# A change to a kernel

A Trainium2 kernel in Tile. Each change is traced through the code before it is run; then its result is given, and at the end why.

## The inputs

From the reference program:

~~~python
D_MODEL = 1024
BATCH = 1
SEQ = 512
DEPTH = 1
CTX_LEN = 256
GRID_W = 64
CHUNK = 128
ROWS_PER_CHUNK = CHUNK // GRID_W
EPS = 1e-6
SSD_HEAD_DIM = 64
SSD_HEADS = D_MODEL // SSD_HEAD_DIM
SSD_WIDTH = SSD_HEADS * SSD_HEAD_DIM
SSD_GROUPS = 4
SSD_STATE = 128
SSD_CONV = 3
DT_MIN = 0.001
DT_MAX = 0.1
GN = SSD_GROUPS * SSD_STATE
N_XBC = SSD_WIDTH + 2 * GN
N_SCAN = N_XBC + 2 * SSD_HEADS
MLP_WIDTH = D_MODEL
MLP_GROUP_DIM = 128
MLP_GROUPS = MLP_WIDTH // MLP_GROUP_DIM
N_IN = N_SCAN + SSD_WIDTH + 2 * MLP_WIDTH + 2 * D_MODEL
N_EXPERTS = 16
EXPERT_FF = D_MODEL
CAPACITY_FACTOR = 2
kernel_name = 'hybrid_ssd_gmlp_ecmoe_dit_prefix'
_first_inputs = setup_inputs
_narrow_inputs = setup_inputs
~~~

The reference program's inputs, by name, type and shape:

~~~text
x: float32 [1, 512, 1024]
c: float32 [1, 1024]
ctx: float32 [1, 256, 1024]
c_ctx: float32 [1024]
ada_w: float32 [1, 1024, 6144]
ada_b: float32 [1, 6144]
norm1_w: float32 [1, 1024]
norm2_w: float32 [1, 1024]
w_in: float32 [1, 1024, 7200]
conv_w: float32 [1, 3, 2048]
conv_b: float32 [1, 2048]
dt_bias: float32 [1, 2, 16]
a_log: float32 [1, 2, 16]
d_skip: float32 [1, 16]
ssd_norm_w: float32 [1, 1024]
sgu_ln_w: float32 [1, 1024]
sgu_ln_b: float32 [1, 1024]
w_s: float32 [1, 8, 128, 128]
b_s: float32 [1, 8, 128]
w_pa: float32 [1, 1024, 1024]
w_pb: float32 [1, 1024, 1024]
w_o: float32 [1, 1024, 1024]
router_w: float32 [1, 1024, 16]
w_gate: float32 [1, 16, 1024, 1024]
w_up: float32 [1, 16, 1024, 1024]
w_down: float32 [1, 16, 1024, 1024]
final_norm_w: float32 [1024]
~~~

## The kernel

This version passes the check below. Parts that the changes do not touch are left out, as marked.

~~~python
from contextlib import ExitStack, nullcontext
import concourse.bass as bass
import concourse.tile as tile
from concourse import mybir
from concourse._compat import with_exitstack
F32 = mybir.dt.float32
F32R = mybir.dt.float32r
BF = mybir.dt.bfloat16
I32 = mybir.dt.int32
I16 = mybir.dt.int16
AF = mybir.ActivationFunctionType
OP = mybir.AluOpType
PSUM = bass.MemoryType.PSUM
DRAM = bass.MemoryType.DRAM
EPS = 1e-6
GELU_C = 0.7978845608028654
GELU_K = 0.044715
NT = 4
NK = 8
NG = 4
NE = 16
NF = 7
NW = 6
AHEAD = 3
SEGB, RBB, EB, GQB = 2, 2, 2, 1
LAST = ((0, 512, 4), (512, 896, 4), (896, 1024, 4))
ONACT = (1, 3)
@with_exitstack
def tile_backbone(
    ctx: ExitStack,
    tc: tile.TileContext,
    x, c, ctx_tok, c_ctx, ada_w, ada_b, norm1_w, norm2_w, w_in, conv_w, conv_b, dt_bias, a_log,
    d_skip, ssd_norm_w, sgu_ln_w, sgu_ln_b, w_s, b_s, w_pa, w_pb, w_o, router_w,
    w_gate, w_up, w_down, final_norm_w, out,
):
    nc = tc.nc
    V, S, G, T = nc.vector, nc.scalar, nc.gpsimd, nc.tensor
    load = nc.sync.dma_start
    def dram(t, off, ap):
        return bass.AP(tensor=t.tensor, offset=t.offset + off, ap=ap)
    def row_bc(t, off=0, n=1024):
        return dram(t, off, [[0, 128], [1, n]])
    xr, outr = x.rearrange("b s d -> (b s) d"), out.rearrange("b s d -> (b s) d")
    cr = ctx_tok.rearrange("b s d -> (b s) d")
    W = w_in.rearrange("l k n -> (l k) n")
    ADA = ada_w.rearrange("l k n -> (l k) n")
    con = ctx.enter_context(tc.tile_pool(name="con", bufs=1))
    wp = ctx.enter_context(tc.tile_pool(name="wp", bufs=2))
    big = ctx.enter_context(tc.tile_pool(name="big", bufs=2))
    es_s = ExitStack()
    sp = es_s.enter_context(tc.tile_pool(name="sp", bufs=2))
    drp = ctx.enter_context(tc.tile_pool(name="drp", bufs=1, space=DRAM))
    es_mid, es_hl, es_xm, es_xmc = ExitStack(), ExitStack(), ExitStack(), ExitStack()
    mid = es_mid.enter_context(tc.tile_pool(name="mid", bufs=1, side="right"))
    hl = es_hl.enter_context(tc.tile_pool(name="hl", bufs=2, side="right"))
    xmp = es_xm.enter_context(tc.tile_pool(name="xmp", bufs=1, side="right"))
    xcp = es_xmc.enter_context(tc.tile_pool(name="xcp", bufs=1, side="right"))
    def wtile():
        return wp.tile([128, 2048], F32, name="w")
    def split(hi, lo, src, lo_eng=None):
        S.copy(hi, src)
        (lo_eng or V).tensor_sub(lo, src, hi.bitcast(F32))
    def wsplit(hi, lo, src, lo_eng=None):
        with tc.high_priority():
            split(hi, lo, src, lo_eng)
    jp = sp.tile([128, 128], I32, bufs=1)
    G.iota(jp, pattern=[[1, 128]], base=0, channel_multiplier=-1)
    ident = con.tile([128, 128], F32)
    V.tensor_scalar(ident, jp, 0.0, None, op0=OP.is_equal)
    vr = sp.tile([128, 128], F32, bufs=1)
    def rows(r0, t, off, n, way=nc.gpsimd):
        way.dma_start(vr[r0:r0 + n, :], dram(t, off, [[128, n], [1, 128]]))
    rows(0, c, 0, 8, nc.scalar)
    rows(8, c_ctx, 0, 8, nc.scalar)
    rows(16, norm1_w, 0, 8, nc.scalar)
    rows(24, ada_b, 0, 16, nc.scalar)
    xt = big.tile([128, NT, 1024], F32, name="F")
    for t in range(NT):
        load(xt[:, t, :], xr[t * 128:(t + 1) * 128, :])
    rows(40, conv_w, 0, 48)
    rows(88, conv_b, 0, 16)
# ... lines 82 to 84 left out
    CW, CB, SNW, LNW, LNB = 40, 88, 104, 112, 120
    le = sp.tile([128, 128], F32, bufs=1)
    ge = sp.tile([128, 128], F32, bufs=1)
    lt = sp.tile([128, 128], F32, bufs=1)
    gt = sp.tile([128, 128], F32, bufs=1)
    ones = mid.tile([128, 128], F32)
    identr = mid.tile([128, 128], F32R)
    V.tensor_scalar(le, jp, 0.0, None, op0=OP.is_ge)
    V.tensor_scalar(ge, jp, 0.0, None, op0=OP.is_le)
    V.tensor_scalar(gt, jp, 0.0, None, op0=OP.is_lt)
    V.tensor_scalar(lt, jp, 0.0, None, op0=OP.is_gt)
    V.tensor_scalar(identr, jp, 0.0, None, op0=OP.is_equal)
    G.memset(ones, 1.0)
    jm = sp.tile([128, 32], I32, bufs=1)
    G.iota(jm, pattern=[[1, 32]], base=128, channel_multiplier=-1)
    V.tensor_scalar(jm, jm, 31, None, op0=OP.bitwise_and)
    sel32 = con.tile([128, 32], F32)
    V.tensor_scalar(sel32, jm, 0.0, None, op0=OP.is_equal)
    i16 = con.tile([16, 16], BF)
    V.tensor_scalar(i16, jm[:16, :16], 0.0, None, op0=OP.is_equal)
    alog = sp.tile([128, 32], F32, bufs=1)
    nc.gpsimd.dma_start(alog, row_bc(a_log, 0, 32))
    dtb = sp.tile([128, 1], F32, bufs=1)
    G.memset(dtb, 0.0)
    nc.gpsimd.dma_start(dtb[0:32, :], dram(dt_bias, 0, [[1, 32], [1, 1]]))
    dsk = sp.tile([128, NK], F32, bufs=1)
    for s in range(2):
        nc.gpsimd.dma_start(dsk[64 * s:64 * s + 64, :], dram(d_skip, s, [[0, 64], [2, NK]]))
    def rsqrt(o, v, scr, n):
        a, y = scr
        V.tensor_scalar(a.bitcast(I32), v.bitcast(I32), 1, None, op0=OP.logical_shift_right)
        V.tensor_scalar(y.bitcast(I32), a.bitcast(I32), -1.0, float(0x5F3759DF), op0=OP.mult, op1=OP.add)
        V.tensor_mul(a, y, y)
        V.tensor_mul(a, a, v)
        V.scalar_tensor_tensor(a, a, -10.0 / 3, a, op0=OP.add, op1=OP.mult)
        V.scalar_tensor_tensor(y, a, 5.0, y, op0=OP.add, op1=OP.mult)
        V.tensor_mul(a, y, y)
        V.scalar_tensor_tensor(a, a, -0.5 * 0.375 ** 3, v, op0=OP.mult, op1=OP.mult)
        V.scalar_tensor_tensor(o, a, 1.5 * 0.375, y, op0=OP.add, op1=OP.mult)
    def conv(pl, pc, m, dl, dc):
        w0, w1, w2 = (hv[:, CW + 16 * k + m:CW + 16 * k + m + 1] for k in range(3))
        b = hv[:, CB + m:CB + m + 1]
        for p, k, d in ((pl, 512, dl), (pc, 256, dc)):
            if p is None:
                continue
            tm = sp.tile([128, 512], F32, name="tm")[:, :k]
            S.activation(tm, p, AF.Identity, bias=b, scale=w1)
            V.scalar_tensor_tensor(tm[:, 1:k], p[:, 0:k - 1], w0, tm[:, 1:k], op0=OP.mult, op1=OP.add)
            V.scalar_tensor_tensor(tm[:, 0:k - 1], p[:, 1:k], w2, tm[:, 0:k - 1], op0=OP.mult, op1=OP.add)
            S.activation(d, tm, AF.Tanh)
            V.scalar_tensor_tensor(d, d, 1.0, tm, op0=OP.add, op1=OP.mult)
    es_p = ExitStack()
    ps = es_p.enter_context(tc.tile_pool(name="ps", bufs=4, space=PSUM))
    def acc():
        return ps.tile([128, 512], F32, name="acc")
    def aux():
        return ps.tile([128, 512], F32, name="aux")
    with tc.tile_pool(name="st", bufs=2) as st:
        vc = mid.tile([128, 128], F32)
        hv = sp.tile([128, 128], F32, bufs=1)
        pv = aux()
        T.transpose(pv[:, :40], vr[:40, :], ident[:40, :40])
        V.tensor_copy(vc[:, :40], pv[:, :40])
        V.tensor_scalar(hv[:, :40], vc[:, :40], 0.5, None, op0=OP.mult)
        adc = sp.tile([128, NK], F32, bufs=1)
        V.tensor_scalar(adc, vc[:, 32:40], 1.0, None, op0=OP.add)
        scp = mid.tile([128, NK, 32], F32)
        V.memset(scp, 0.0)
        th = st.tile([128, 16], F32)
        S.activation(th, hv[:, 0:16], AF.Tanh)
        for s in range(2):
            V.scalar_tensor_tensor(scp[:, :, s], th[:, 8 * s:8 * s + 8], 1.0, hv[:, 8 * s:8 * s + 8],
                                   op0=OP.add, op1=OP.mult)
        aw, wr = {}, {}
        def load_ada(kt):
            aw[kt] = wtile() if kt % 2 else st.tile([128, 2048], F32, name="aw", bufs=1)
            a4 = aw[kt].rearrange("p (k s j) -> p k s j", k=NK, s=2)
            for s in range(2):
                load(a4[:, :, s, :], dram(ADA, s * 1024 + kt * 128, [[6144, 128], [6144 * 128, NK], [1, 128]]))
        def load_g0(kt):
            wr[kt] = st.tile([128, 512], F32, name="w0", bufs=AHEAD)
            r = slice(kt * 128, kt * 128 + 128)
            load(wr[kt][:, 0:256], W[r, 0:256])
            load(wr[kt][:, 256:384], W[r, 1024:1152])
            load(wr[kt][:, 384:512], W[r, 1536:1664])
        ct = st.tile([128, 4096], F32, bufs=1)
        load_ada(0)
        load_g0(0)
        for t in range(2):
            load(ct[:, t * 1024:(t + 1) * 1024], cr[t * 128:(t + 1) * 128, :])
        for kt in range(1, AHEAD):
            load_ada(kt)
            load_g0(kt)
        ss = st.tile([128, 6], F32)
        rr = st.tile([128, 6], F32)
        sc1 = st.tile([128, 6], F32)
        sc2 = st.tile([128, 6], F32)
        toks = [xt[:, t, :] for t in range(NT)] + [ct[:, t * 1024:(t + 1) * 1024] for t in range(2)]
        junk = st.tile([128, 1024], BF, bufs=1)
        for grp in ((0, 4), (4, 6)):
            sl = slice(*grp)
            for t in range(*grp):
                S.activation(junk, toks[t], AF.Square, accum_out=ss[:, t:t + 1])
            V.tensor_scalar(ss[:, sl], ss[:, sl], 1.0 / 1024, EPS, op0=OP.mult, op1=OP.add)
            rsqrt(rr[:, sl], ss[:, sl], (sc1[:, sl], sc2[:, sl]), 0)
            for t in range(*grp):
                if t in ONACT:
                    S.activation(toks[t], toks[t], AF.Copy, scale=rr[:, t:t + 1])
                else:
                    V.tensor_scalar(toks[t], toks[t], rr[:, t:t + 1], None, op0=OP.mult)
        mod = sp.tile([128, NK, 4], F32, bufs=1)
        def gemv(kt):
            a3 = aw[kt].rearrange("p (k n) -> p k n", k=NK)
            p = aux()
            for kk in range(NK):
                q = kk % 4
                T.matmul(p[32 * q:32 * q + 32, :256], scp[:, kk, :], a3[:, kk, :], start=kk < 4, stop=kk >= 4)
            ar = st.tile([128, 256], F32, name="ar")
            V.tensor_copy(ar, p[:, :256])
            p = aux()
            for s in range(2):
                T.matmul(p[:, 2 * s:2 * s + 2], ar[:, s * 128:(s + 1) * 128], sel32[:, 0:2], start=True, stop=True)
            V.tensor_scalar(mod[:, kt, 0:2], p[:, 0:2], vc[:, 24 + kt:25 + kt], None, op0=OP.add)
            V.tensor_scalar(mod[:, kt, 2:4], p[:, 2:4], adc[:, kt:kt + 1], vc[:, 16 + kt:17 + kt],
                            op0=OP.add, op1=OP.mult)
            if kt + AHEAD < NK:
                load_ada(kt + AHEAD)
        gemv(0)
        xT = big.tile([128, NK, 512], F32, name="F")
        cT = ct[:, 2048:].rearrange("p (k t) -> p k t", k=NK)
        for kt in range(NK):
            p = aux()
            for t in range(NT):
                T.transpose(p[:, t * 128:(t + 1) * 128], xt[:, t, kt * 128:(kt + 1) * 128], ident)
            S.copy(xT[:, kt, :], p)
        for k2 in range(NK // 2):
            p = aux()
            for j in range(2):
                for t in range(2):
                    T.transpose(p[:, (2 * j + t) * 128:(2 * j + t + 1) * 128],
                                ct[:, t * 1024 + (2 * k2 + j) * 128:t * 1024 + (2 * k2 + j + 1) * 128], ident)
            V.tensor_copy(cT[:, 2 * k2:2 * k2 + 2, :], p)
        xmh = xmp.tile([128, NK, 512], F32R, name="xmh")
        xml = xmp.tile([128, NK, 512], F32R, name="xml")
        xch = xcp.tile([128, NK, 256], F32R)
        xcl = xcp.tile([128, NK, 256], F32R)
        acc0 = [acc() for _ in range(4)]
        accc = [aux() for _ in range(2)]
        cslot = [accc[0][:, 0:256], accc[1][:, 0:256], accc[0][:, 256:512]]
        def modulate(kt):
            if kt + AHEAD < NK:
                load_g0(kt + AHEAD)
            wh = hl.tile([128, 1024], F32R, name="wh")[:, :512]
            wl = hl.tile([128, 1024], F32R, name="wl")[:, :512]
            split(wh, wl, wr[kt])
            V.tensor_scalar(xT[:, kt, :], xT[:, kt, :], mod[:, kt, 2:3], mod[:, kt, 0:1], op0=OP.mult, op1=OP.add)
            split(xmh[:, kt, :], xml[:, kt, :], xT[:, kt, :])
            V.tensor_scalar(cT[:, kt, :], cT[:, kt, :], mod[:, kt, 3:4], mod[:, kt, 1:2], op0=OP.mult, op1=OP.add)
            split(xch[:, kt, :], xcl[:, kt, :], cT[:, kt, :])
            return wh, wl
        def project0(kt, wh, wl):
            st_, sp_ = kt == 0, kt == NK - 1
            for b in range(4):
                bs = slice(b * 128, (b + 1) * 128)
                T.matmul(acc0[b], wh[:, bs], xmh[:, kt, :], start=st_, stop=False)
                T.matmul(acc0[b], wh[:, bs], xml[:, kt, :], start=False, stop=False)
                T.matmul(acc0[b], wl[:, bs], xmh[:, kt, :], start=False, stop=sp_)
            for b in range(3):
                bs = slice(b * 128, (b + 1) * 128)
                first = st_ and b < 2
                T.matmul(cslot[b], wh[:, bs], xch[:, kt, :], start=first, stop=False, skip_group_check=True)
                T.matmul(cslot[b], wh[:, bs], xcl[:, kt, :], start=False, stop=False, skip_group_check=True)
                T.matmul(cslot[b], wl[:, bs], xch[:, kt, :], start=False, stop=sp_, skip_group_check=True)
        pv = aux()
        T.transpose(pv[:, :128], vr, ident)
        V.tensor_copy(vc[:, 40:], pv[:, 40:128])
        V.tensor_scalar(hv[:, 40:], vc[:, 40:], 0.5, None, op0=OP.mult)
        gemv(1)
        nxt = modulate(0)
        for kt in range(NK):
            cur = nxt
            if kt + 2 < NK:
                gemv(kt + 2)
            if kt + 1 < NK:
                nxt = modulate(kt + 1)
            project0(kt, *cur)
        y = big.tile([128, NK, 512], F32, name="F")
        grp = {}
        def new_group(g):
            grp[g] = dict(
                BT=sp.tile([128, 512], F32, name="BT"), CT=sp.tile([128, 512], F32, name="CT"),
                xk=sp.tile([128, NT, 256], F32, name="xk"), bk=sp.tile([128, NT, 128], F32, name="bk"),
                xck=sp.tile([128, 2, 256], F32, name="xck"), bck=sp.tile([128, 2, 128], F32, name="bck"))
            return grp[g]
        def to_tokens(src, csrc, dst, cdst):
            p = aux()
            for t in range(NT):
                T.transpose(p[:, t * 128:(t + 1) * 128], src[:, t * 128:(t + 1) * 128], ident)
            S.copy(dst, p.rearrange("p (t n) -> p t n", t=NT))
            p = aux()
            for t in range(2):
                T.transpose(p[:, t * 128:(t + 1) * 128], csrc[:, t * 128:(t + 1) * 128], ident)
            V.tensor_copy(cdst, p[:, :256].rearrange("p (t n) -> p t n", t=2))
        def finish(g, kind, pl, pc):
            d = grp[g]
            m = (2 * g, 2 * g + 1, 8 + g, 12 + g)[kind]
            dl = (y[:, 2 * g, :], y[:, 2 * g + 1, :], d["BT"], d["CT"])[kind]
            cx = sp.tile([128, 256], F32, name="cx") if kind < 3 else None
            conv(pl, pc, m, dl, cx)
            if kind < 2:
                cs = slice(kind * 128, kind * 128 + 128)
                to_tokens(dl, cx, d["xk"][:, :, cs], d["xck"][:, :, cs])
            elif kind == 2:
                to_tokens(dl, cx, d["bk"], d["bck"])
        new_group(0)
        for b in range(4):
            finish(0, b, acc0[b], cslot[b] if b < 3 else None)
    es_d = ExitStack()
    sd = es_d.enter_context(tc.tile_pool(name="sd", bufs=2))
    def hl_tile(a, b):
        return [hl.tile([128, 1024], F32R, name=n)[:, :a * b].rearrange("p (a b) -> p a b", a=a) for n in ("wh", "wl")]
    def block(p, wh, wl, rh, rl):
        for kt in range(NK):
            T.matmul(p, wh[:, kt, :], rh[:, kt, :], start=kt == 0, stop=False)
            T.matmul(p, wh[:, kt, :], rl[:, kt, :], start=False, stop=False)
            T.matmul(p, wl[:, kt, :], rh[:, kt, :], start=False, stop=kt == NK - 1)
    def w_cols(src, c0, n):
        return dram(src, c0, [[src.shape[1], 128], [128 * src.shape[1], NK], [1, n]])
    scr = sd.tile([128, 2, 512], F32, name="seg", bufs=SEGB).rearrange("p a b -> p (a b)")
    dtw = scr[:, :256].rearrange("p (k n) -> p k n", k=NK)
    load(dtw, w_cols(W, 2048, 32))
    scr = sd.tile([128, 2, 512], F32, name="seg", bufs=SEGB).rearrange("p a b -> p (a b)")
    dth = scr[:, :768]
    for o, n, parts in ((0, 512, (xT,)), (512, 256, (xch.bitcast(F32), xcl.bitcast(F32)))):
        p = acc()[:, :n]
        ops = [(k, a) for k in (0, 4) for a in parts]
        for i, (k, a) in enumerate(ops):
            for q in range(4):
                T.matmul(p[32 * q:32 * q + 32, :], dtw[:, k + q, :], a[:, k + q, :],
                         start=i == 0, stop=i == len(ops) - 1)
        V.tensor_scalar(dth[:, o:o + n], p, dtb[:, 0:1], None, op0=OP.add)
    p = aux()
    for t in range(6):
        T.matmul(p[:, 32 * t:32 * t + 32], dth[:, 128 * t:128 * t + 128], sel32, start=True, stop=True)
    dt = sp.tile([128, 6, 32], F32, bufs=1)
    dA = sp.tile([128, 6, 32], F32, bufs=1)
    w2 = sp.tile([128, 6, 32], F32, bufs=1)
    cd = sp.tile([128, 6, 32], F32, bufs=1)
    cum = sp.tile([128, NT, 32], F32, bufs=1)
    scr = sd.tile([128, 2, 512], F32, name="seg", bufs=SEGB).rearrange("p a b -> p (a b)")
# ... lines 335 to 337 left out
    S.activation(db, db, AF.Exp, scale=-1.0)
    V.tensor_scalar(dc, db, 2.0, None, op0=OP.add)
# ... lines 340 to 345 left out
    V.scalar_tensor_tensor(de, de, 1.0, db, op0=OP.add, op1=OP.mult)
    V.tensor_scalar(da, da, 0.0, None, op0=OP.max)
    V.scalar_tensor_tensor(dt.rearrange("p t h -> p (t h)"), de, 2.0, da, op0=OP.mult, op1=OP.add)
    S.activation(alog, alog, AF.Exp)
    V.scalar_tensor_tensor(dA, dt, -1.0, alog[:, None, :].to_broadcast([128, 6, 32]), op0=OP.mult, op1=OP.mult)
    p = aux()
    pc3 = p[:, 0:128].rearrange("p (t h) -> p t h", h=32)
    pe3 = p[:, 128:320].rearrange("p (t h) -> p t h", h=32)
    for s, (cu, en) in enumerate(((le, gt), (ge, lt))):
        h = slice(16 * s, 16 * s + 16)
        T.matmul(pc3[:, :, h], cu, dA[:, 0:NT, h], start=True, stop=True)
        T.matmul(pe3[:, :, h], en, dA[:, :, h], start=True, stop=True)
    T.matmul(p[:, 320:512], ones, dA.rearrange("p t h -> p (t h)"), start=True, stop=True)
    V.tensor_copy(cum, pc3)
    S.activation(w2, pe3, AF.Exp)
    V.tensor_mul(w2, w2, dt)
    S.activation(cd, p[:, 320:512].rearrange("p (t h) -> p t h", h=32), AF.Exp)
    p = aux()
    for t in range(NT):
        T.transpose(p[:32, 128 * t:128 * t + 128], cum[:, t, :], ident)
    scr = sd.tile([128, 2, 512], F32, name="seg", bufs=SEGB)
    V.tensor_scalar(scr[:32, 0, :], p[:32, :], -1.0, None, op0=OP.mult)
    cumd = drp.tile([32, 512], F32)
    load(cumd, scr[:32, 0, :])
    def cum_rows(m):
        rf = sd.tile([128, 2, 512], F32, name="seg", bufs=SEGB)
        rb = sd.tile([128, 2, 512], F32, name="rb", bufs=RBB)
        for r, h in ((rf, 2 * m), (rb, 2 * m + 16)):
            a = cumd[h:h + 2, :]
            load(r, bass.AP(tensor=a.tensor, offset=a.offset, ap=[[0, 128], [512, 2], [1, 512]]))
        E = []
        for s in range(2):
            e = sd.tile([128, 512], F32, name=f"E{s}", bufs=EB)
            for hh in range(2):
                h = 16 * s + 2 * m + hh
                load(e[64 * hh:64 * hh + 64, :], cumd[h:h + 1, :].to_broadcast([64, 512]))
            E.append(e)
        return rf, rb, E
    nxt_rows = cum_rows(0)
    def bc4(a, n):
        return a[:, :, :, None].to_broadcast([128, a.shape[1], 4, n])
    def ssd_group(g):
        nonlocal nxt_rows
        d = grp[g]
        cb = aux()
        for t in range(NT):
            ts_ = slice(t * 128, t * 128 + 128)
            T.matmul(cb[:, ts_], d["BT"][:, ts_], d["CT"][:, ts_], start=True, stop=True)
        H = []
        for s in range(2):
            hs = slice(16 * s + 4 * g, 16 * s + 4 * g + 4)
            xw = sd.tile([128, NT, 256], F32, name="xw")
            G.tensor_mul(xw[:, 0:2].rearrange("p t (h q) -> p t h q", h=4),
                         d["xck"].rearrange("p t (h q) -> p t h q", h=4), bc4(w2[:, 4:6, hs], 64))
            p = aux().rearrange("p (t n) -> p t n", t=2)
            for t in range(2):
                T.matmul(p[:, t, :], d["bck"][:, t, :], xw[:, t, :], start=True, stop=True)
            hin = sd.tile([128, NT, 256], F32, name="hin")
            H.append(hin)
            def cdb(t):
                return cd[:, t, hs, None].to_broadcast([128, 4, 64])
            def h4(a):
                return a.rearrange("p (h q) -> p h q", h=4)
            i0, o0 = (0, 1) if s == 0 else (1, 0)
            first = 0 if s == 0 else 3
            V.tensor_mul(h4(hin[:, first, :]), h4(p[:, i0, :]), cdb(4 + o0))
            V.tensor_add(hin[:, first, :], hin[:, first, :], p[:, o0, :])
            xw = sd.tile([128, NT, 256], F32, name="xw")
            t0 = 0 if s == 0 else 1
            G.tensor_mul(xw[:, 0:3].rearrange("p t (h q) -> p t h q", h=4),
                         d["xk"][:, t0:t0 + 3].rearrange("p t (h q) -> p t h q", h=4), bc4(w2[:, t0:t0 + 3, hs], 64))
            order = (0, 1, 2) if s == 0 else (3, 2, 1)
            p = None
            for k, t in enumerate(order):
                if k != 1:
                    p = aux().rearrange("p (t n) -> p t n", t=2)
                j = k % 2 if k < 2 else 0
                T.matmul(p[:, k % 2, :], d["bk"][:, t, :], xw[:, t - t0, :], start=True, stop=True)
                if k == 0:
                    continue
                for kk in ((0, 1) if k == 1 else (2,)):
                    tt = order[kk]
                    nx = tt + 1 if s == 0 else tt - 1
                    V.tensor_mul(h4(hin[:, nx, :]), h4(hin[:, tt, :]), cdb(tt))
                    V.tensor_add(hin[:, nx, :], hin[:, nx, :], p[:, kk % 2, :])
            yield
        cbm = []
        for s, mask in enumerate((le, ge)):
            q = sd.tile([128, 512], F32, name=f"cb{s}", bufs=1)
            V.tensor_mul(q.rearrange("p (t i) -> p t i", t=NT), cb.rearrange("p (t i) -> p t i", t=NT),
                         mask[:, None, :].to_broadcast([128, NT, 128]))
            cbm.append(q)
        for b in range(2):
# ... lines 439 to 442 left out
            gq = sd.tile([128, 2, 512], F32, name="gq", bufs=GQB)
            for hh in range(2):
                h = 2 * m + hh
                for t in range(NT):
                    ts_ = slice(t * 128, t * 128 + 128)
                    a, q = seg[:, hh, ts_], gq[:, hh, ts_]
                    S.activation(a, a, AF.Identity, bias=cum[:, t, h:h + 1])
# ... lines 450 to 456 left out
            yield
            py = aux()
            for t in range(NT):
                ts_ = slice(t * 128, t * 128 + 128)
                for hh in range(2):
                    q = slice(64 * (2 * b + hh), 64 * (2 * b + hh) + 64)
                    T.matmul(py[64 * hh:64 * hh + 64, ts_], d["xk"][:, t, q], seg[:, hh, ts_], start=True, stop=True)
            V.scalar_tensor_tensor(y[:, m, :], y[:, m, :], dsk[:, m:m + 1], py, op0=OP.mult, op1=OP.add)
            for s in range(2):
                e = E[s]
                S.activation(e, e, AF.Exp, scale=-1.0)
                po = aux()
                for t in range(NT):
                    ts_ = slice(t * 128, t * 128 + 128)
                    T.matmul(po[:, ts_], H[s][:, t, 128 * b:128 * b + 128], d["CT"][:, ts_], start=True, stop=True)
                V.tensor_mul(e, e, po)
                G.tensor_add(y[:, m, :], y[:, m, :], e)
                yield
    def steps(gen, n):
        for _ in range(n):
            next(gen, None)
    def group_weights():
        for g in range(1, NG):
            for part in range(2):
                w = wtile().rearrange("p (k n) -> p k n", k=NK)
                if part == 0:
                    load(w, w_cols(W, 256 * g, 256))
                else:
                    load(w[:, :, 0:128], w_cols(W, 1024 + 128 * g, 128))
                    load(w[:, :, 128:256], w_cols(W, 1536 + 128 * g, 128))
                for b in range(2):
                    wh, wl = hl_tile(NK, 128)
                    wsplit(wh, wl, w[:, :, b * 128:(b + 1) * 128], G if part and b else None)
                    yield g, 2 * part + b, wh, wl
    def ahead(gen):
        cur = next(gen)
        for n in gen:
            yield cur
            cur = n
        yield cur
    scans = ssd_group(0)
    for g, kind, wh, wl in ahead(group_weights()):
# ... lines 499 to 508 left out
        if kind == 3:
            steps(scans, 99)
            scans = ssd_group(g)
    def token_major(src, n0, lh, ll, evac, wt=lambda nb: wtile()):
        def weights():
            for nb in range(4):
                w = wt(nb).rearrange("p (k n) -> p k n", k=NK)
                load(w, w_cols(src, n0 + 256 * nb, 256))
                for kh in range(2):
                    wh, wl = hl_tile(4, 256)
                    wsplit(wh, wl, w[:, 4 * kh:4 * kh + 4, :])
                    yield nb, kh, wh, wl
        for nb, kh, wh, wl in ahead(weights()):
            if kh == 0:
                pp = [acc()[:, :256] for _ in range(NT)]
            for t in range(NT):
                for k in range(4):
                    kt = 4 * kh + k
                    a = slice(128 * t, 128 * t + 128)
                    T.matmul(pp[t], lh[:, kt, a], wh[:, k, :], start=kt == 0, stop=False)
                    T.matmul(pp[t], ll[:, kt, a], wh[:, k, :], start=False, stop=False)
# ... lines 530 to 533 left out
    def gelu2(o, p, a):
        S.activation(a, p, AF.Square)
        V.tensor_scalar(a, a, GELU_C * GELU_K, GELU_C, op0=OP.mult, op1=OP.add)
        V.tensor_mul(a, a, p)
        S.activation(o, a, AF.Tanh)
        V.scalar_tensor_tensor(o, o, 1.0, p, op0=OP.add, op1=OP.mult)
    vt = big.tile([128, NT, 1024], F32, name="F")
    bn = sp.tile([128, NT, 2, 6], F32, bufs=1)
    def v_out(nb, t, p):
        a = sp.tile([128, 512], F32, name="tm")[:, :256]
        gelu2(vt[:, t, 256 * nb:256 * nb + 256], p, a)
        if nb % 2:
            V.bn_stats(bn[:, t, nb // 2, :], vt[:, t, 256 * nb - 256:256 * nb + 256])
    for _ in token_major(W, 4128, xmh, xml, v_out):
        steps(scans, 2)
    steps(scans, 99)
    mv = sp.tile([128, NT, 2], F32, bufs=1)
    r4 = sp.tile([128, 3, NT], F32, bufs=1)
    vv = sp.tile([128, NT], F32, bufs=1)
# ... lines 553 to 563 left out
    def expert_slots():
        while True:
            for _ in range(5):
                yield first()
            for _ in range(NW):
                yield etile()
            for _ in range(2):
                yield wtile()
            for _ in range(NF):
                yield ep.tile([128, 2048], F32, name="f", bufs=NF)
    def chunks(pr):
        if pr < NE // 2 - 1:
            return ((0, 512, 4), (512, 1024, 4))
        return LAST
    def expert_pieces():
        slots = expert_slots()
        for pr in range(NE // 2):
            cuts = [(m, 2 * i, 2, 0, 1024) for m in range(2) for i in range(4)]
            cuts += [(2, k, nk, c0, c1) for c0, c1, nk in chunks(pr) for k in range(0, NK, nk)]
            for m, k, nk, c0, c1 in cuts:
                for e in (2 * pr, 2 * pr + 1):
                    w = next(slots)
                    w = w[:, :nk * (c1 - c0)].rearrange("p (k n) -> p k n", k=nk)
                    load(w, dram(exw[m], (e * 1024 + k * 128) * 1024 + c0,
                                 [[1024, 128], [128 * 1024, nk], [1, c1 - c0]]))
                    yield w
    pieces = expert_pieces()
    queue = []
    def fetch(n):
        while len(queue) < n:
            w = next(pieces, None)
            if w is None:
                return
            queue.append(w)
    def piece():
        fetch(1)
        w = queue.pop(0)
        fetch(6 + NW + NF)
        return w
    e0 = ctx.enter_context(tc.tile_pool(name="e0", bufs=5))
    def first():
        return e0.tile([128, 2048], F32, name="e")
    tabs, sums, stage = first(), first(), first()
    es_g = ExitStack()
    gp = es_g.enter_context(tc.tile_pool(name="gp", bufs=2))
    def tmp(name, n=512):
        return gp.tile([128, 512], F32, name=name)[:, :n]
    def R(name):
        return gp.tile([128, NK, 512], F32R, name=name, bufs=1)
    def cols(src, c0):
        w = None
        for m in range(NK):
            if m % 2 == 0:
                w = wtile().rearrange("p (k n) -> p k n", k=NK)
                load(w, w_cols(src, c0 + 128 * m, 256))
            wh, wl = hl_tile(NK, 128)
            wsplit(wh, wl, w[:, :, 128 * (m % 2):128 * (m % 2) + 128])
            yield m, wh, wl
    modd = drp.tile([4, 1024], F32)
    def modulation(i):
        a = sums[:, :1024]
        for k in range(NK):
            w = stage[:, 1024 * (k % 2):1024 * (k % 2) + 1024]
            load(w, dram(ADA, k * 128 * 6144 + 1024 * i, [[6144, 128], [1, 1024]]))
            sc = scp[:, k, 0:1]
            if k == 0:
                V.tensor_scalar(a, w, sc, None, op0=OP.mult)
            else:
                V.scalar_tensor_tensor(a, w, sc, a, op0=OP.mult, op1=OP.add)
            yield
        b = sums[:, 1024:]
        load(b[0:1, :], dram(ada_b, 1024 * i, [[0, 1], [1, 1024]]))
        V.tensor_add(a[0:1, :], a[0:1, :], b[0:1, :])
        p = aux()[:, :256]
        for k in range(4):
            T.matmul(p[32 * k:32 * k + 32, :], ones[:, 0:32], a[:, 256 * k:256 * k + 256], start=True, stop=True)
        S.copy(b[:, 256:512], p)
        for k in range(4):
            load(modd[i - 2:i - 1, 256 * k:256 * k + 256], b[32 * k:32 * k + 1, 256:512])
    def modulations():
        for i in (2, 3, 4, 5):
            yield from modulation(i)
    mods = modulations()
    wsr = stage[:, :1024].rearrange("p (k n) -> p k n", k=NK)
    load(wsr, dram(w_s, 0, [[128, 128], [128 * 128, NK], [1, 128]]))
    bsb = tabs[:, :1024].rearrange("p (k n) -> p k n", k=NK)
    load(bsb.rearrange("p k n -> p (k n)"), row_bc(b_s))
    wst = tabs[:, 1024:].rearrange("p (k n) -> p k n", k=NK)
    fetch(2)
    for h in range(2):
        p = aux()
        hs = slice(4 * h, 4 * h + 4)
        for k in range(4):
            T.transpose(p[:, 128 * k:128 * k + 128], wsr[:, 4 * h + k, :], ident)
        S.copy(wst[:, hs, :], p.rearrange("p (k n) -> p k n", k=4))
        p = aux()
        T.matmul(p, ones, wst[:, hs, :].rearrange("p k n -> p (k n)"), start=True, stop=True)
        for k in range(4):
            m = 4 * h + k
            V.scalar_tensor_tensor(bsb[:, m, :], p[:, 128 * k:128 * k + 128], vc[:, LNB + m:LNB + m + 1],
                                   bsb[:, m, :], op0=OP.mult, op1=OP.add)
    sgh, sgl = R("rh"), R("rl")
    for m, wh, wl in ahead(cols(W, 3104)):
# ... lines 667 to 669 left out
        gelu2(ut, pu, tmp("t0"))
        pm = aux()
        for t in range(NT):
            T.matmul(pm[:, 128 * t:128 * t + 128], vt[:, t, 128 * m:128 * m + 128], wst[:, m, :],
                     start=True, stop=True)
        a = tmp("t0")
        V.scalar_tensor_tensor(a.rearrange("p (t i) -> p t i", t=NT), pm.rearrange("p (t i) -> p t i", t=NT),
                               vc[:, LNW + m:LNW + m + 1], bsb[:, m, None, :].to_broadcast([128, NT, 128]),
                               op0=OP.mult, op1=OP.add)
        V.scalar_tensor_tensor(a, a, 0.5, ut, op0=OP.mult, op1=OP.mult)
        split(sgh[:, m, :], sgl[:, m, :], a)
        steps(mods, 1)
    mb = big.tile([128, NK, 512], F32, name="F")
    def pairs(ga_, wa):
        for (m, gh, gl), w in zip(ga_, wa):
            yield m, True, gh, gl
            yield m, False, w[1], w[2]
    for m, is_gate, wh, wl in ahead(pairs(cols(W, 6176), cols(w_pb.rearrange("l k n -> (l k) n"), 0))):
        p = acc()
        if is_gate:
            block(p, wh, wl, xmh, xml)
            tb = tmp("t0")
            S.activation(tb, p, AF.Tanh, scale=0.5)
        else:
            block(p, wh, wl, sgh, sgl)
            V.scalar_tensor_tensor(mb[:, m, :], tb, 1.0, p, op0=OP.add, op1=OP.mult)
        steps(mods, 1)
    ga = gp.tile([128, NK, 512], F32, bufs=1)
    for m, wh, wl in ahead(cols(W, 2080)):
# ... lines 699 to 701 left out
        S.activation(a, pz, AF.Tanh, scale=0.5)
# ... lines 703 to 705 left out
        if m % 2 == 0:
            S.activation(b, y[:, m, :], AF.Square)
        else:
            S.activation(a, y[:, m, :], AF.Square)
            G.tensor_add(b, b, a)
        steps(mods, 2)
    steps(mods, 99)
    fetch(5)
    pss = aux()
    for g in range(NG):
        T.matmul(pss[32 * g:32 * g + 32, :], ones[:, 0:32], ga[:, 4 + g, :], start=True, stop=True)
    va, r0, r1, r2 = tmp("t0"), tmp("t1"), tmp("t2"), tmp("t0")
    V.tensor_scalar(va, pss, 1.0 / 256, 4 * EPS, op0=OP.mult, op1=OP.add)
    rsqrt(r2, va, (r0, r1), 512)
    rh = gp.tile([128, 512], F32R, bufs=1)
    rl = gp.tile([128, 512], F32R, bufs=1)
    split(rh, rl, r2)
    for m, wh, wl in ahead(cols(W, 5152)):
# ... lines 724 to 727 left out
    for g in range(NG):
        p = aux()
        one = identr[:, 32 * g:32 * g + 1].to_broadcast([128, 128])
        T.matmul(p, one, rh, start=True, stop=False)
        T.matmul(p, one, rl, start=False, stop=True)
        for m in (2 * g, 2 * g + 1):
            a = tmp("t0")
            V.scalar_tensor_tensor(a, y[:, m, :], vc[:, SNW + m:SNW + m + 1], p, op0=OP.mult, op1=OP.mult)
            split(sdh[:, m, :], sdl[:, m, :], a)
    x2 = big.tile([128, NT, 1024], F32, name="F")
    for t in range(NT):
        load(x2[:, t, :], xr[t * 128:(t + 1) * 128, :])
    mgh = xmp.tile([128, NK, 512], F32R, name="xmh")
    mgl = xmp.tile([128, NK, 512], F32R, name="xml")
    for m, wh, wl in ahead(cols(w_pa.rearrange("l k n -> (l k) n"), 0)):
# ... lines 743 to 749 left out
    rp = ctx.enter_context(tc.tile_pool(name="rp", bufs=1))
    ew = ctx.enter_context(tc.tile_pool(name="ew", bufs=NW))
    def etile():
        return ew.tile([128, 2048], F32, name="e")
    def half(name, n=512):
        return rp.tile([128, 512], F32, name=name)[:, :n]
    def full(name, bufs=1):
        return rp.tile([128, 1024], F32, name=name, bufs=bufs)
    g1b = full("m0")
    load(g1b, modd[0:1, :].to_broadcast([128, 1024]))
    V.tensor_scalar(g1b, g1b, 0.5, None, op0=OP.mult)
    mrow = half("t1")[:32, :128]
    load(mrow[0:16, :], modd[1:3, :].rearrange("a (k n) -> (a k) n", n=128))
    for k, a in enumerate((norm2_w, final_norm_w)):
        load(mrow[16 + 8 * k:24 + 8 * k, :], dram(a, 0, [[128, 8], [1, 128]]))
    mcol = rp.tile([128, 32], F32, bufs=1)
    rw = mid.tile([128, 256], F32, name="rw").rearrange("p (k n) -> p k n", k=NK)
    V.memset(rw, 0.0)
    load(rw[:, :, 0:16], dram(router_w, 0, [[16, 128], [128 * 16, NK], [1, 16]]))
    rwl = rp.tile([128, 2, 16], F32, bufs=1)
    lshift = rp.tile([128, 16], F32, bufs=1)
    def router_weights():
        p = aux()
        T.transpose(p[:, 0:32], mrow, ident[:32, :32])
        V.tensor_copy(mcol, p[:, 0:32])
        V.scalar_tensor_tensor(mcol[:, 8:16], mcol[:, 8:16], 1.0, mcol[:, 16:24], op0=OP.add, op1=OP.mult)
    def router_shift():
        p = aux()
        for k in range(NK):
            g = slice(32 * (k % 4), 32 * (k % 4) + 32)
            T.matmul(p[g, 0:1], rw[:, k, :], mcol[:, k:k + 1], start=k < 4, stop=k > 3)
        a = half("t0", 1)
        V.tensor_copy(a, p[:, 0:1])
        p = aux()
        T.matmul(p[:, 0:16], a.to_broadcast([128, 128]), sel32[:, 0:16], start=True, stop=True)
        V.tensor_copy(lshift, p[:, 0:16])
        V.tensor_mul(rw, rw, mcol[:, 8:16, None].to_broadcast([128, NK, 32]))
    places = rp.tile([128, 64], I16, bufs=1)
    G.iota(places, pattern=[[1, 64]], base=1, channel_multiplier=0)
    h = big.tile([128, NT, 1024], F32, name="F")
    ssq = rp.tile([128, NT, 4], F32, bufs=1)
    def residual(nb, t, p):
        cs = slice(256 * nb, 256 * nb + 256)
        a = half("t0", 256)
        V.tensor_mul(a, p, g1b[:, cs])
        V.tensor_add(h[:, t, cs], a, x2[:, t, cs])
        S.activation(a, h[:, t, cs], AF.Square, accum_out=ssq[:, t, nb:nb + 1])
    pl, pt = aux(), aux()
    def logits(nb):
        at = full("m1").rearrange("p (k n) -> p k n", k=2)
# ... lines 800 to 821 left out
    for i, _ in enumerate(token_major(w_o.rearrange("l k n -> (l k) n"), 0, mgh, mgl, residual)):
# ... lines 823 to 839 left out
    ep = ctx.enter_context(tc.tile_pool(name="ep", bufs=2, side="right"))
    fetch(7 + NW + NF)
    aff = rp.tile([128, NT, 16], F32, name="aff")
    rst = rp.tile([128, 8, NT], F32, name="rst")
    q = [rst[:, k, :] for k in range(8)]
    V.tensor_reduce(q[0], ssq, axis=mybir.AxisListType.X, op=OP.add)
# ... lines 846 to 850 left out
    def bc16(a):
        return a[:, :, None].to_broadcast([128, NT, 16])
    V.tensor_reduce(q[4], aff, axis=mybir.AxisListType.X, op=OP.max)
    V.tensor_sub(aff, aff, bc16(q[4]))
    S.activation(aff, aff, AF.Exp)
    V.tensor_reduce(q[5], aff, axis=mybir.AxisListType.X, op=OP.add)
# ... lines 857 to 874 left out
    pw = ctx.enter_context(tc.tile_pool(name="pw", bufs=2, space=PSUM))
    g2k = full("m0")
    load(g2k, modd[3:4, :].to_broadcast([128, 1024]))
    def pick(ks):
        ot = ep.tile([128, NT, 128], F32, name="ot", bufs=1)
        V.tensor_tensor(ot.rearrange("p t (e s) -> p t e s", e=2), ks[:, :, :, None].to_broadcast([128, NT, 2, 64]),
                        places[:, None, None, :].to_broadcast([128, NT, 2, 64]), op=OP.is_equal)
        return ot
    p = pw.tile([128, 512], F32, name="pd")
# ... lines 884 to 895 left out
    V.tensor_scalar(chosen, work, 0.0, None, op0=OP.is_lt)
    V.tensor_tensor_scan(count, chosen, chosen, 0.0, op0=OP.add, op1=OP.max)
    slott = rp.tile([128, NT, 16], F32, bufs=1)
    def places_of():
        p = pw.tile([128, 512], F32, name="pd")
        for k, a in enumerate((chosen, count)):
            for t in range(NT):
                T.matmul(p[:, 64 * k + 16 * t:64 * k + 16 * t + 16], a[:, 128 * t:128 * t + 128], i16,
                         start=True, stop=True)
        st_ = slott.rearrange("p t e -> p (t e)")
        S.copy(st_, p[:, :64])
        V.tensor_mul(st_, st_, p[:, 64:128])
    def route(pr, ot):
        p = pw.tile([128, 512], F32, name="x")
        for t in range(NT):
            T.matmul(p[:, 0:2], ot[:, t, :], aff[:, t, 2 * pr:2 * pr + 2], start=t == 0, stop=t == NT - 1)
        gi = ep.tile([128, 1], F32, name="gi")
        for e in range(2):
            V.tensor_scalar(gi[64 * e:64 * e + 64, :], p[64 * e:64 * e + 64, e:e + 1], 0.5, None, op0=OP.mult)
        p = pw.tile([128, 512], F32, name="x")
        for t in range(NT):
            T.transpose(p[:, 128 * t:128 * t + 128], ot[:, t, :], ident)
        oh = ep.tile([128, 512], F32R if pr == NE // 2 - 1 else F32, name="ot", bufs=1)
        S.copy(oh, p)
        return oh, gi
    def channels(xt_, ot, ks):
        p = pw.tile([128, 512], F32, name="x")
        for j, k in enumerate(ks):
            o = p[:, 128 * j:128 * j + 128]
            for t in range(NT):
                T.matmul(o, x2[:, t, 128 * k:128 * k + 128], ot[:, t, :], start=t == 0, stop=t == NT - 1)
            S.activation(xt_[:, k, :], o, AF.Identity, scale=mcol[:, 8 + k:9 + k], bias=mcol[:, k:k + 1])
    def tokens():
        return full("m1").rearrange("p (k n) -> p k n", k=NK)
    def project(name, op, ready=None):
        p = pw.tile([128, 2, 512], F32, name=name, bufs=1)
# ... lines 932 to 942 left out
    fin = rp.tile([128, 8, NT], F32, name="rst")
    q = [fin[:, k, :] for k in range(8)]
    def ready(kp):
        if kp == 3:
            places_of()
        channels(xg, ot, (2 * kp, 2 * kp + 1))
    for pr in range(NE // 2):
# ... lines 950 to 953 left out
        for hf in range(2):
# ... lines 955 to 958 left out
        for hf in range(2):
            b = gs[hf]
            V.tensor_mul(b, b, pu[:, hf, :])
            p = pw.tile([128, 512], F32, name="x")
# ... lines 963 to 965 left out
        def down(c0, c1, nk, behind=None):
            pd = pw.tile([128, 512], F32, name="pd", bufs=2)[:, :c1 - c0]
            for k0 in range(0, NK, nk):
                w = [piece() for _ in range(2)]
                with tc.issue_after(behind.ins) if behind and (k0 or c0 > 512) else nullcontext():
                    for k in range(nk):
                        kt = k0 + k
                        for e in range(2):
                            T.matmul(pd[64 * e:64 * e + 64, :], ht[:, kt, 64 * e:64 * e + 64], w[e][:, k, :],
                                     start=kt == 0, stop=kt == NK - 1)
            return pd
        def evac(name, c0, c1, pd):
            a = half(name, c1 - c0)
            V.scalar_tensor_tensor(a, pd, gi[:, 0:1], g2k[:, c0:c1], op0=OP.mult, op1=OP.mult)
            return a
        def scatter(c0, c1, a):
            for t in range(NT):
                p = pw.tile([128, 512], F32, name="x")[:, :c1 - c0]
                T.matmul(p, oh[:, 128 * t:128 * t + 128], a, start=True, stop=True)
                V.tensor_add(h[:, t, c0:c1], h[:, t, c0:c1], p)
        def banks(i):
            if i == len(LAST) - 1:
                p = pw.tile([128, 512], F32, name="x").rearrange("p (t n) -> p t n", t=NT)
                return [p[:, t, :] for t in range(NT)]
            pp = [pw.tile([128, 2, 512], F32, name=n, bufs=1) for n in ("pg", "pu")]
            return [pp[t // 2][:, t % 2, :] for t in range(NT)]
# ... lines 992 to 1008 left out
        if last:
            (a0, a1, ak), (b0, b1, bk), (c0, c1, ck) = LAST
            junk = [ep.tile([128, 2048], F32, name="f", bufs=NF) for _ in range(2)]
            def halves(a):
                n = a.shape[1]
                y2 = ep.tile([128, 2048], F32R, name="f", bufs=NF)
                split(y2[:, :n], y2[:, n:2 * n], a)
                return y2[:, :n], y2[:, n:2 * n]
# ... lines 1017 to 1034 left out
    fnw = pw.tile([128, 2, 512], F32, name="pg", bufs=1)
# ... lines 1036 to 1041 left out
        for hf in range(2):
# ... lines 1043 to 1045 left out
_INS = ['x', 'c', 'ctx', 'c_ctx', 'ada_w', 'ada_b', 'norm1_w', 'norm2_w', 'w_in', 'conv_w', 'conv_b', 'dt_bias',
        'a_log', 'd_skip', 'ssd_norm_w', 'sgu_ln_w', 'sgu_ln_b', 'w_s', 'b_s', 'w_pa', 'w_pb', 'w_o', 'router_w',
        'w_gate', 'w_up', 'w_down', 'final_norm_w']
_OUTS = [((1, 512, 1024), 'float32')]
def kernel(**inputs):
# ... lines 1051 to 1057 left out
    for name in _INS:
        a = _np.ascontiguousarray(inputs[name])
        arrays[f"in_{name}_dram"] = a
        args.append(nc.dram_tensor(f"in_{name}_dram", a.shape, _mybir.dt.from_np(a.dtype), kind="ExternalInput").ap())
    for i, (shape, dtype) in enumerate(_OUTS):
        dt = _mybir.dt.from_np(_np.dtype(dtype))
        args.append(nc.dram_tensor(f"out_{i}_dram", shape, dt, kind="ExternalOutput").ap())
# ... lines 1065 to 1070 left out
~~~

## The check

Each version is built for the chip and then run in the instruction-level simulator with its race detector on. The run must end, and the outputs must be finite and agree with the reference within bounds. A version can fail by a data race, a semaphore race, a deadlock, NaN or inf, wrong values, a read of memory that it has not written, or a refusal by the build. The simulator fills memory that was never written with NaN and refuses most reads of bytes that still belong to an earlier tile. Tile gives a tile its slot at its first write; tiles of one tag take their slots in the order in which the code first writes them, while other ready work may be reordered; a deadlock over slots is found when the kernel is built. The race detector takes semaphore waits and drains, with what follows from them, as order. Queue order serves between TensorE's matmuls and transposes, except in the row-tile case below; on another engine it does not order a compute instruction's write after an earlier compute instruction's read, whatever the distance. It also counts as data races, when nothing orders them, two engines on one PSUM bank and 32-partition quadrant, reads included; two matmuls from different row tiles of one tiling mode into one bank and quadrant; and two Pool instructions in which different Q7 cores both read or both write the same 16 partitions, the cores being counted from each operand's start partition. A wait on an engine's compute instruction covers its earlier compute instructions. Most reads of SBUF or PSUM bytes last written under another tensor's name are refused, padding included.

## Change 1, to the kernel above

~~~diff
--- before.py
+++ after.py
@@ -22,6 +22,7 @@
 NF = 7
 NW = 6
 AHEAD = 3
+HALF = NK // 2
 SEGB, RBB, EB, GQB = 2, 2, 2, 1
 LAST = ((0, 512, 4), (512, 896, 4), (896, 1024, 4))
 ONACT = (1, 3)
@@ -156,11 +157,11 @@
             V.scalar_tensor_tensor(scp[:, :, s], th[:, 8 * s:8 * s + 8], 1.0, hv[:, 8 * s:8 * s + 8],
                                    op0=OP.add, op1=OP.mult)
         aw, wr = {}, {}
-        def load_ada(kt):
-            aw[kt] = wtile() if kt % 2 else st.tile([128, 2048], F32, name="aw", bufs=1)
-            a4 = aw[kt].rearrange("p (k s j) -> p k s j", k=NK, s=2)
-            for s in range(2):
-                load(a4[:, :, s, :], dram(ADA, s * 1024 + kt * 128, [[6144, 128], [6144 * 128, NK], [1, 128]]))
+        def load_ada(hf, i):
+            aw[hf, i] = wtile() if (HALF * hf + i) % 3 else st.tile([128, 2048], F32, name="aw", bufs=1)
+            a = aw[hf, i].rearrange("p (k s n) -> p k s n", k=2, s=2)
+            for kk in range(2):
+                load(a[:, kk], dram(ADA, (2 * i + kk) * 128 * 6144 + 512 * hf, [[6144, 128], [1024, 2], [1, 512]]))
         def load_g0(kt):
             wr[kt] = st.tile([128, 512], F32, name="w0", bufs=AHEAD)
             r = slice(kt * 128, kt * 128 + 128)
@@ -168,13 +169,15 @@
             load(wr[kt][:, 256:384], W[r, 1024:1152])
             load(wr[kt][:, 384:512], W[r, 1536:1664])
         ct = st.tile([128, 4096], F32, bufs=1)
-        load_ada(0)
+        for i in range(HALF):
+            load_ada(0, i)
         load_g0(0)
         for t in range(2):
             load(ct[:, t * 1024:(t + 1) * 1024], cr[t * 128:(t + 1) * 128, :])
         for kt in range(1, AHEAD):
-            load_ada(kt)
             load_g0(kt)
+        for i in range(HALF):
+            load_ada(1, i)
         ss = st.tile([128, 6], F32)
         rr = st.tile([128, 6], F32)
         sc1 = st.tile([128, 6], F32)
@@ -193,30 +196,41 @@
                 else:
                     V.tensor_scalar(toks[t], toks[t], rr[:, t:t + 1], None, op0=OP.mult)
         mod = sp.tile([128, NK, 4], F32, bufs=1)
-        def gemv(kt):
-            a3 = aw[kt].rearrange("p (k n) -> p k n", k=NK)
-            p = aux()
-            for kk in range(NK):
-                q = kk % 4
-                T.matmul(p[32 * q:32 * q + 32, :256], scp[:, kk, :], a3[:, kk, :], start=kk < 4, stop=kk >= 4)
-            ar = st.tile([128, 256], F32, name="ar")
-            V.tensor_copy(ar, p[:, :256])
-            p = aux()
-            for s in range(2):
-                T.matmul(p[:, 2 * s:2 * s + 2], ar[:, s * 128:(s + 1) * 128], sel32[:, 0:2], start=True, stop=True)
-            V.tensor_scalar(mod[:, kt, 0:2], p[:, 0:2], vc[:, 24 + kt:25 + kt], None, op0=OP.add)
-            V.tensor_scalar(mod[:, kt, 2:4], p[:, 2:4], adc[:, kt:kt + 1], vc[:, 16 + kt:17 + kt],
-                            op0=OP.add, op1=OP.mult)
-            if kt + AHEAD < NK:
-                load_ada(kt + AHEAD)
-        gemv(0)
+        def rows_of(hf, p, first, end):
+            for i in range(first, end):
+                a = aw[hf, i].rearrange("p (k s n) -> p k s n", k=2, s=2)
+                for s in range(2):
+                    for kk in range(2):
+                        q = 64 * s + 32 * kk
+                        T.matmul(p[q:q + 32, :], scp[:, 2 * i + kk, :], a[:, kk, s, :], start=i == 0, stop=i == HALF - 1)
+        def columns(hf, p):
+            ar = st.tile([128, 512], F32, name="ar", bufs=1)
+            V.tensor_copy(ar, p)
+            p = aux()[:, :4 * HALF].rearrange("p (k s r) -> p k s r", k=HALF, s=2)
+            for k in range(HALF):
+                for s in range(2):
+                    g = slice(64 * s, 64 * s + 64)
+                    T.matmul(p[:, k, s, :], ar[g, k * 128:(k + 1) * 128], sel32[g, 0:2], start=True, stop=True)
+            ks = slice(HALF * hf, HALF * hf + HALF)
+            def both(a):
+                return a[:, ks, None].to_broadcast([128, HALF, 2])
+            V.tensor_add(mod[:, ks, 0:2], p[:, :, 0, :], both(vc[:, 24:32]))
+            V.tensor_add(mod[:, ks, 2:4], p[:, :, 1, :], both(adc))
+            V.tensor_mul(mod[:, ks, 2:4], mod[:, ks, 2:4], both(vc[:, 16:24]))
+        pm = aux()
+        rows_of(0, pm, 0, 2)
         xT = big.tile([128, NK, 512], F32, name="F")
         cT = ct[:, 2048:].rearrange("p (k t) -> p k t", k=NK)
         for kt in range(NK):
             p = aux()
             for t in range(NT):
                 T.transpose(p[:, t * 128:(t + 1) * 128], xt[:, t, kt * 128:(kt + 1) * 128], ident)
-            S.copy(xT[:, kt, :], p)
+            if kt % 2:
+                V.tensor_copy(xT[:, kt, :], p)
+            else:
+                S.copy(xT[:, kt, :], p)
+        rows_of(0, pm, 2, HALF)
+        columns(0, pm)
         for k2 in range(NK // 2):
             p = aux()
             for j in range(2):
@@ -231,17 +245,18 @@
         acc0 = [acc() for _ in range(4)]
         accc = [aux() for _ in range(2)]
         cslot = [accc[0][:, 0:256], accc[1][:, 0:256], accc[0][:, 256:512]]
+        kept = [st.tile([128, 1024], F32R, name=f"k{k}", bufs=1) for k in range(HALF)]
         def modulate(kt):
             if kt + AHEAD < NK:
                 load_g0(kt + AHEAD)
-            wh = hl.tile([128, 1024], F32R, name="wh")[:, :512]
-            wl = hl.tile([128, 1024], F32R, name="wl")[:, :512]
+            wh, wl = kept[kt % HALF][:, :512], kept[kt % HALF][:, 512:]
+            V.tensor_scalar(xT[:, kt, :], xT[:, kt, :], mod[:, kt, 2:3], mod[:, kt, 0:1], op0=OP.mult, op1=OP.add)
             split(wh, wl, wr[kt])
-            V.tensor_scalar(xT[:, kt, :], xT[:, kt, :], mod[:, kt, 2:3], mod[:, kt, 0:1], op0=OP.mult, op1=OP.add)
             split(xmh[:, kt, :], xml[:, kt, :], xT[:, kt, :])
+            return wh, wl
+        def modulate_ctx(kt):
             V.tensor_scalar(cT[:, kt, :], cT[:, kt, :], mod[:, kt, 3:4], mod[:, kt, 1:2], op0=OP.mult, op1=OP.add)
             split(xch[:, kt, :], xcl[:, kt, :], cT[:, kt, :])
-            return wh, wl
         def project0(kt, wh, wl):
             st_, sp_ = kt == 0, kt == NK - 1
             for b in range(4):
@@ -249,25 +264,32 @@
                 T.matmul(acc0[b], wh[:, bs], xmh[:, kt, :], start=st_, stop=False)
                 T.matmul(acc0[b], wh[:, bs], xml[:, kt, :], start=False, stop=False)
                 T.matmul(acc0[b], wl[:, bs], xmh[:, kt, :], start=False, stop=sp_)
+        def project0_ctx(kt, wh, wl):
+            st_, sp_ = kt == 0, kt == NK - 1
             for b in range(3):
                 bs = slice(b * 128, (b + 1) * 128)
                 first = st_ and b < 2
                 T.matmul(cslot[b], wh[:, bs], xch[:, kt, :], start=first, stop=False, skip_group_check=True)
                 T.matmul(cslot[b], wh[:, bs], xcl[:, kt, :], start=False, stop=False, skip_group_check=True)
                 T.matmul(cslot[b], wl[:, bs], xch[:, kt, :], start=False, stop=sp_, skip_group_check=True)
+        parts = [modulate(kt) for kt in range(HALF)]
+        for kt in range(HALF):
+            project0(kt, *parts[kt])
         pv = aux()
         T.transpose(pv[:, :128], vr, ident)
         V.tensor_copy(vc[:, 40:], pv[:, 40:128])
         V.tensor_scalar(hv[:, 40:], vc[:, 40:], 0.5, None, op0=OP.mult)
-        gemv(1)
-        nxt = modulate(0)
-        for kt in range(NK):
-            cur = nxt
-            if kt + 2 < NK:
-                gemv(kt + 2)
-            if kt + 1 < NK:
-                nxt = modulate(kt + 1)
-            project0(kt, *cur)
+        for kt in range(HALF):
+            modulate_ctx(kt)
+            project0_ctx(kt, *parts[kt])
+        pm = aux()
+        rows_of(1, pm, 0, HALF)
+        columns(1, pm)
+        for kt in range(HALF, NK):
+            part = modulate(kt)
+            modulate_ctx(kt)
+            project0(kt, *part)
+            project0_ctx(kt, *part)
         y = big.tile([128, NK, 512], F32, name="F")
         grp = {}
         def new_group(g):
~~~

### Trace

**1. The hunks.**
- `HALF = 4`.
- `load_ada(hf, i)` takes a new layout `p k s n` (2×2×512). Its tile is `wtile()` (tag "w", 2 slots) or "aw" (1 slot), chosen by `(4*hf+i) % 3`.
- All eight `load_ada` calls are issued up front, with `load_g0(0..2)` and the `ct` loads between the two halves.
- `gemv` becomes `rows_of` (PSUM `pm`, tag "aux", 4 slots) and `columns` (`ar` [128,512], a new `aux` tile, matmuls on 64-row slices, writes to `mod`).
- The `xT` copies alternate between VectorE and ScalarE. `pm` stays open across the eight transpose tiles.
- `kept` adds four F32R [128,1024] tiles in `st`, replacing the `hl` tiles. `modulate` and `project0` are split into token and context parts.
- The main loop is reordered into two halves.

**2. `load_ada` indices.** The offset is `(2*i+kk)*128*6144 + 512*hf`, and the pattern is `[[6144,128],[1024,2],[1,512]]`. So `a[p,kk,s,n]` = ADA[row (2i+kk)·128+p, column 1024·s+512·hf+n]. The last case, i=3, kk=1, hf=1, reaches row 1023 and column 2047, inside the tensor. The two DMAs fill all 2048 columns of the tile.

**3. Do the weight slots deadlock?** With j = 4·hf+i, j=0,3,6 use "aw" and j=1,2,4,5,7 use "w". The readers run in order j=0..7 on TensorE.
- j=3 needs j=0 released, which happens in `rows_of(0, pm, 0, 2)`.
- j=4 needs j=1, j=5 needs j=2, j=6 needs j=3, and j=7 needs j=4 (first trip of `rows_of(1, ...)`).

Each release depends on matmuls of earlier j, on `scp` and on an `aux` slot. The j=7 load waits on `rows_of(1,...)` i=0, whose `pm` slot is traced next. `load_g0(3..)` is independent ready work that may be reordered around it. No cycle arises from these tags.

**4. Do the `aux` slots suffice?** Four slots exist.
- `pv` is released after its copy. `pm` holds one slot and the eight transposes rotate through the other three.
- `columns(0)` takes one slot, and `pm` is released by `V.tensor_copy(ar, p)`.
- The first writes in code order are then the cT transposes, the second `pv`, `accc[0]`, `accc[1]`, the second `pm` and the second `columns` tile.
- The peak is `accc`×2 + `pm` + `p` = 4, and `pm` is already released once `ar` is copied.

The count fits.

**5. "w0" and `kept`.** `wr[3]` is loaded in `modulate(0)` and needs the slot of `wr[0]`, which `split(wh, wl, wr[0])` frees. The same chain runs up to `wr[7]`, loaded in `modulate(4)` before the split of `wr[4]`. `kept[0]` is rewritten in `modulate(4)` after `project0_ctx(0)` in code order, on the same tile, so Tile tracks that write-after-read. Both halves of `kept[k]` are written by `split` before any matmul reads them.

**6. Accumulation in `rows_of`.** q = 64·s+32·kk takes the values 0, 32, 64, 96, one quadrant each. `scp[:, 2i+kk, :]` has 32 columns and the output is 512 fp32, one bank. `start=i == 0` opens each quadrant once. The Trainium skill, "PSUM — Partial Sum Buffer", states that groups in different quadrants of a bank are independent. The transposes in between write other live tiles, hence other banks. All four matmuls contract over partitions 0–127, so they are column tiles of the same row tile. All 128×512 elements are written before `V.tensor_copy(ar, p)`.

**7. Values in `columns`.** `jm` = (128+j−p)&31, so `sel32[p,j]` is 1 where p mod 32 = j. For s=0, `ar[0:64, 128k:128k+128]` against `sel32[0:64, 0:2]` sums rows j and 32+j, the kk=0 and kk=1 partials of the shift. For s=1, rows 64+j and 96+j give the scale. `mod[:, ks, 0:2]` gets the shift plus `vc[:, 24:32]`, and `mod[:, ks, 2:4]` gets (scale+`adc`)·`vc[:, 16:24]`, as in the old `gemv`. Channel block 4·hf+k matches column 512·hf+128k. The arithmetic is right. Each VectorE add has one PSUM input.

**8. Do the matmuls of `columns` collide?** The line is `T.matmul(p[:, k, s, :], ar[g, k * 128:(k + 1) * 128], sel32[g, 0:2], start=True, stop=True)` with `g = slice(64 * s, 64 * s + 64)`.
- k=0, s=0: operands start at partition 0, 64 rows. Output is partitions 0–127, columns 0:2.
- k=0, s=1: operands start at partition 64, 64 rows. Output is partitions 0–127, columns 2:4.
- k=1, s=0 writes columns 4:6 from row tile 0 again, and k=3, s=1 writes columns 14:16 from row tile 64.

The Trainium skill, "TensorE: Matmul & The Clock Gate", states that the row position of a tile follows the operands' start partition and that matmuls in distinct row groups run concurrently. Both matmuls are 64 rows by 128 columns, so they share one tiling mode.

All eight write the single tile `p = aux()[:, :16]`, one bank, in all four quadrants. They are neighbours on the TensorE queue. Their column ranges are disjoint and neither reads the other's result, and nothing from another engine lies between them: the `ar` inputs come from the one `V.tensor_copy(ar, p)` before the first. Tile gives two TensorE instructions queue order only, and the check does not accept queue order across row tiles.

The PSUM page of the Trainium skill warns that different row tiles writing one bank and quadrant need software synchronisation, and that at 1–2 columns the sums go silently wrong. The old `gemv` used `ar[:, ...]` and `sel32[:, 0:2]` over all 128 rows, a single row tile. The new pair (k=0,s=0), (k=0,s=1) in `columns(0, pm)` is an unordered bank conflict on every schedule.

**9. Remaining places.**
- `cslot`: `first = st_ and b < 2` is unchanged and kt still runs 0..7 in order, so `cslot[2]` overwrites on bits cleared by b=0.
- The alternating `xT` copies read a different `aux` tile per kt, one engine per tile.
- `mod[:, 4:8]` is written by `columns(1)` before `modulate(4)`.
- `cT` is written before `modulate_ctx(0)`.

**10. Space.** `st` grows by 16 KiB for `kept`. `ar` stays at 2 KiB (2×1 KiB before). Visible pools while `st` is open, per partition:
- `wp` 16, `big` 32, `xmp` 32, `xcp` 16, `hl` 8 KiB.
- `sp` about 38 KiB (tm 4, BT/CT 8, xk 8, bk 4, xck 4, bck 2, cx 2, small tiles about 6).
- `mid` about 3.5 and `con` about 1 KiB.
- `st` 8+6+16+2+2+16 plus small tiles, about 51 KiB.

That is roughly 197 KiB against about 208. Lines left out may add to `sp`, so the total cannot be closed, but the printed lines fit.

**11. Weighing.** Slots, indices and values close in steps 2–7 and 9. A refusal for space would come first, but the printed tiles leave about 10 KiB free. The conflict of step 8 is certain on every schedule and is met in the first `columns` call. The version should build and then fail with a data race on the PSUM bank written from row tiles 0 and 64.

Verdict before the run: it fails with a data race (chance of passing: 7 in 100).

### Result

The version failed with a data race.

~~~text
PsumBankConflict: PSUM bank conflict (core 0): PE WRITE(aux_292) and the earlier PE WRITE(aux_292) both use PSUM bank 0, partitions 0-31, and nothing orders them: the earlier instruction is PE instruction #50 and engine PE is only synchronized with PE instructions through #49. PSUM collision: two Tensor Engine matmuls from different row tiles (stationary operands at SBUF partitions 0 and 64, tiling mode 64x128) write the same PSUM bank quadrant (partitions 0-127 and 0-127) without ordering. The PE array runs different row tiles of one tiling mode concurrently; on trn2 this is NRT error 1004 (PSUM_COLLISION) at 4 or more fp32 columns per matmul and silently wrong sums at 1-2 columns.
Prior Instruction I-293 :  PE Matmult wait:S[DVE_49]>=33 out=[dt.float32@aux_292_set:[[512, 128], [1, 2]]] in=[dt.float32@sel32_115_set:[[32, 64], [1, 2]], dt.float32@ar_290_set:[[512, 64], [1, 128]]] start_tensor_calc=True stop_tensor_calc=True tile_size=(64, 128) tile_position=(0, 0) 
Current Instruction I-294 :  PE Matmult out=[dt.float32@aux_292_set+2:[[512, 128], [1, 2]]] in=[dt.float32@sel32_115_set+2048:[[32, 64], [1, 2]], dt.float32@ar_290_set+32768:[[512, 64], [1, 128]]] start_tensor_calc=True stop_tensor_calc=True tile_size=(64, 128) tile_position=(64, 0) 
~~~

## Trying a fix

Step 8 found it: I-293 and I-294 are its pair k=0, s=0 and s=1, row tiles 0 and 64 of mode 64x128, both writing `aux_292` in bank 0. One 128-row matmul per block, over a zero-masked selector, removes the second row tile without another PSUM slot.

~~~diff
--- before.py
+++ after.py
@@ -204,12 +204,16 @@
                         q = 64 * s + 32 * kk
                         T.matmul(p[q:q + 32, :], scp[:, 2 * i + kk, :], a[:, kk, s, :], start=i == 0, stop=i == HALF - 1)
+        sel4 = st.tile([128, 4], F32, bufs=1)
+        V.memset(sel4, 0.0)
+        for s in range(2):
+            g = slice(64 * s, 64 * s + 64)
+            V.tensor_copy(sel4[g, 2 * s:2 * s + 2], sel32[g, 0:2])
         def columns(hf, p):
             ar = st.tile([128, 512], F32, name="ar", bufs=1)
             V.tensor_copy(ar, p)
-            p = aux()[:, :4 * HALF].rearrange("p (k s r) -> p k s r", k=HALF, s=2)
+            flat = aux()[:, :4 * HALF]
             for k in range(HALF):
-                for s in range(2):
-                    g = slice(64 * s, 64 * s + 64)
-                    T.matmul(p[:, k, s, :], ar[g, k * 128:(k + 1) * 128], sel32[g, 0:2], start=True, stop=True)
+                T.matmul(flat[:, 4 * k:4 * k + 4], ar[:, k * 128:(k + 1) * 128], sel4, start=True, stop=True)
+            p = flat.rearrange("p (k s r) -> p k s r", k=HALF, s=2)
             ks = slice(HALF * hf, HALF * hf + HALF)
             def both(a):
~~~

Every matmul of `columns` now contracts all 128 rows, so queue order serves. Columns 0:2 of `sel4` see only rows 0-63 and columns 2:4 only rows 64-127, giving the same sums in the same places. The `aux` count is unchanged and `sel4` holds four floats per partition. The failing version already built, so slots and space held; what remains is a fault later in the run that this one hid. Chance of passing: 86 in 100.

The patched version passed the check.

The run confirms the single row tile: `columns` passes with all 128 rows contracted, on the simulator only, as the patched version was not run on a chip. The patch cures the fault, since zeros in `sel4` replace the row split. It adds one small tile in `st`. The printed lines show no other place to mend.

## Why change 1 failed

The PSUM page cited in step 8 gives the rule: different row tiles may not write one bank at the same time, and software has to separate them. Disjoint columns do not help. A chip would be harmed: the message gives silently wrong sums at 1–2 columns per matmul, and these write 2 (not run on a chip).

The trace in hindsight. Step 8 decided it, naming the pair that the message reports.

Step 10 is false at "`hl` 8 KiB". The tags "wh" and "wl" are 4 KiB each with `bufs=2`, which makes 16 KiB. Step 10 is also low at "small tiles about 6": the printed small `sp` tiles add up to nearly 8 KiB. The total "roughly 197 KiB" becomes about 206, and "about 10 KiB free" in step 11 becomes about 2. That sum still omits any tiles in the left-out lines.

The failing version was built and simulated, which settles the doubt over space and the slot counts of steps 3–5. The patched version keeps the indices of steps 2 and 6 and the sums of step 7, and its pass bears them out.

To carry over. When a change slices matmul operands to start at different SBUF partitions (here 0 and 64, 64 rows each), check whether those matmuls write the same PSUM bank and quadrant with no wait between them. Disjoint columns and TensorE queue order do not separate different row tiles of one tiling mode.
